# A change to a kernel

A Trainium2 kernel in raw Bass. Each change is traced through the code before it is run; then its result is given, and at the end why.

## The inputs

From the reference program:

~~~python
D_MODEL = 1024
BATCH = 1
SEQ = 1024
DEPTH = 2
CTX_LEN = 256
GRID_W = 64
MIX_W = D_MODEL
FOURIER_W = MIX_W // 4
FOURIER_GROUPS = 4
FOURIER_GD = FOURIER_W // FOURIER_GROUPS
POOL_W = MIX_W // 4
POOL_WINDOWS = (2, 4, 8, 16)
POOL_GD = POOL_W // len(POOL_WINDOWS)
ATTN_W = MIX_W - FOURIER_W - POOL_W
QK_DIM = 64
V_DIM = 2 * QK_DIM
N_HEADS = ATTN_W // V_DIM
QK_W = N_HEADS * 2 * QK_DIM
Q_BLOCK = 128
ROPE_THETA = 10000.0
EPS = 1e-6
A_OFF = 0
B_OFF = A_OFF + FOURIER_W
Q_OFF = B_OFF + POOL_W
K_OFF = Q_OFF + QK_W
V_OFF = K_OFF + QK_W
G_OFF = V_OFF + ATTN_W
IN_W = G_OFF + MIX_W
DEPTH_2 = 1
CHUNK = 64
SUB = 16
N_SUB = CHUNK // SUB
A_HEADS = 8
A_DK = 128
A_KEY = A_HEADS * A_DK
A_DV = D_MODEL // A_HEADS
B_HEADS = 4
B_KEY = D_MODEL // 2
B_DK = B_KEY // B_HEADS
B_DV = D_MODEL // B_HEADS
B_RANK = 16
B_GATE_NORM = 16.0
C_HEADS = 8
C_DK = 128
C_KEY = C_HEADS * C_DK
C_DV = D_MODEL // C_HEADS
C_CONV = 4
C_QKV = 2 * C_KEY + D_MODEL
D_FF = 4 * D_MODEL
def setup_inputs(seed=0):
    out = dict(first_inputs(seed))
    for name, value in second_inputs(seed + 1).items():
        if name != "x":
            out[name + "_2"] = value
    return out
def setup_inputs(seed=0):
    import zlib
    import numpy as np
    out = dict(_drawn_inputs(seed))
    spreads = {}
    factors = {'qk_norm_g': 8.0, 'lam_vecs': 2.81, 'subln_g': 3.789}
    for name, (base, spread) in spreads.items():
        noise = np.random.default_rng([zlib.crc32(name.encode()), seed]).standard_normal(out[name].shape)
        drawn = base * np.exp(spread * noise) if base else spread * noise
        out[name] = jnp.asarray(drawn.astype(out[name].dtype))
    for name, factor in factors.items():
        out[name] = (out[name] * factor).astype(out[name].dtype)
    return out
~~~

## The kernel

This version passes the check below. Parts that the changes do not touch are left out, as marked.

~~~python
from contextlib import ExitStack, contextmanager
import math
import concourse.bass as bass
import concourse.mybir as mybir
F32 = mybir.dt.float32
F32R = mybir.dt.float32r
ALU = mybir.AluOpType
ACT = mybir.ActivationFunctionType
AX = mybir.AxisListType
P = 128
D = 1024
KD = D // P
SEQ, CTX = 1024, 256
# ... lines 14 to 17 left out
CH = 512
# ... lines 19 to 41 left out
    before = nc.snapshot_sems()
# ... lines 43 to 45 left out
def modulations(C):
    nc, ins = C.nc, C.ins
    NCH = 3 * D // CH
    NB = 4
    N = DEPTH * NCH
    with ExitStack() as st:
        sb = lambda n, s: st.enter_context(nc.sbuf_tensor(f"m_{n}", s, F32))
        sem = lambda n: nc.alloc_semaphore(f"m_{n}")
# ... lines 54 to 80 left out
        block = st.enter_context(nc.Block())
# ... lines 82 to 126 left out
        def _(pool):
            pool.memset(C.minus_half[:], -0.5)
            for q, n in enumerate(NORMED):
                pool.memset(C.n_eps[:, q], n * EPS)
            pool.memset(C.ones[:], 1.0)
            pool.memset(C.zero_shift[:], 0.0)
        @block.scalar
        def _(act):
            act.wait_ge(s_c, 32)
            act.activation(sc[:], cT[:], ACT.Silu).then_inc(s_sc, 1)
            act.wait_ge(s_lp, 1)
            act.activation(ls[:, :, 2:4], ls[:, :, 0:2], ACT.Exp).then_inc(s_le, 1)
            act.wait_ge(s_narrow, 32)
            act.copy(C.narrow_hi[:], narrow[:]).then_inc(s_hi, 1)
        @block.tensor
        def _(pe):
            def turn(l):
                pe.wait_ge(s_ev, NCH * l + 4)
                if l == 0:
                    pe.wait_ge(s_id, 16)
                for j in range(16):
                    mm = pe.transpose(psT[:, l, j, :], mrow[:, l, j * P:(j + 1) * P], C.ident[0:2, 0:2])
                mm.then_inc(s_T, 1)
            pe.wait_ge(s_sc, 1)
            for n in range(N):
                l, j = n // NCH, n % NCH
                pe.wait_ge(s_w[n % NB], 16 * (n // NB + 1))
                if n >= NB:
                    pe.wait_ge(s_ev, n - NB + 1)
                for k in range(KD):
                    mm = pe.matmul(ps[0:2, n % NB, :], sc[:, k, :], w[:, n % NB, k, :], start=(k == 0), stop=(k == KD - 1))
                mm.then_inc(s_mm, 1)
                if j == 4:
                    turn(l)
# ... lines 161 to 198 left out
def norm_project(C, tag, x_in, norms, segs, gains=(), next_loads=None):
    nc, ins = C.nc, C.ins
    NB = 8
    SG = 4
    KH = KD // 2
    with ExitStack() as st:
        sb = lambda n, s, dt=F32: st.enter_context(nc.sbuf_tensor(f"{tag}_{n}", s, dt))
        sem = lambda n: nc.alloc_semaphore(f"{tag}_{n}")
# ... lines 207 to 209 left out
        stg = sb("stg", [P, SG, CH])
        XB = 4
# ... lines 212 to 218 left out
        pt = ps[:, NB - 2:NB, :].rearrange("p b (k n) -> p (b k) n", n=P)
# ... lines 220 to 224 left out
        s_eA = sem("taken_by_act")
        s_eD = sem("taken_by_dve")
        s_st = [sem(f"stored{q}") for q in range(SG)]
# ... lines 228 to 237 left out
        s_gn = sem("gain_multiplied")
        s_on = sem("head_gains_loaded")
        block = st.enter_context(nc.Block())
# ... lines 241 to 258 left out
        def _(pe):
# ... lines 260 to 305 left out
            for x, s in enumerate(plan):
                per, group = s["per"], s["group"]
                with pe.Fori(1 if x == 0 else 0, s["steps"]) as i:
                    for b in range(group):
                        c = s["c0"] + group * i + b
                        for kh in range(2):
                            pe.wait_ge(s_wl[kh], c + 1)
                            for j in range(per):
                                u = b * per + j
                                if kh == 0:
                                    base = (s["n0"] - s["dist"]) // 2 + (group * per // 2) * i
                                    pe.wait_ge(s_eA if u % 2 == 0 else s_eD, base + u // 2 + 1 + NB // 2)
# ... lines 318 to 343 left out
        def wait_taken(eng, s, i, u):
            gp = s["group"] * s["per"]
            eng.wait_ge(s_mm, s["n0"] + gp * i + u + 1)
            eng.wait_ge(s_st[u % SG], 16 * (s["n0"] // SG + (gp // SG) * i + u // SG + 1))
        @block.scalar
        def _(act):
            act.sem_inc(s_eA, NB // 2)
# ... lines 351 to 353 left out
            def take(s, i, u):
                wait_taken(act, s, i, u)
                act.activation(stg[:, u % SG, :], ps[:, u, :], s["act"] or ACT.Copy, scale=0.5 if s["act"] == ACT.Tanh else 1.0).then_inc(s_eA if u % 2 == 0 else s_eD, 1)
# ... lines 357 to 363 left out
            def shape(i):
# ... lines 365 to 368 left out
                for k in range(KH):
                    e = act.activation(full[:, i % 2, k, :], pt[:, k, :], ACT.Identity,
                                       bias=C.shift[:, r, k:k + 1], scale=C.scale[:, r, k:k + 1])
# ... lines 372 to 385 left out
        def _(pool):
            def root(i):
                pool.wait_ge(s_ms, i + 1)
                inverse_root(C, pool, rs[:, i:i + 1], ms[:, i:i + 1], D).then_inc(s_rs, 1)
            def rest(i):
                t = normed[i][0]
                pool.wait_ge(s_hA, i + 1)
                pool.tensor_tensor(part(C.lo, 0, t), full[:, i % 2, 0:KH], part(C.hi, 0, t), ALU.subtract).then_inc(s_lA, 1)
            root(0)
            root(1)
            for i in range(NN):
                rest(i)
                for n in squared(i):
                    root(n)
            if gains:
                pool.wait_ge(s_on, 16 * len(gains))
                for on, _ in gains:
                    pool.tensor_scalar(on[:], on[:], 0.5, None, ALU.mult)
                pool.drain()
            for s in plan:
                if s["gain"] is not None:
                    n = s["gain"].shape[-1]
                    with pool.Fori(0, s["chunks"]) as i:
                        for u in range(NB):
                            pool.wait_ge(s_eA if u % 2 == 0 else s_eD, s["n0"] // 2 + (NB // 2) * i + u // 2 + 1 + NB // 2)
                            x = stg[:, u % SG, :].rearrange("p (h n) -> p h n", n=n)
                            pool.tensor_tensor(x, x, s["gain"].unsqueeze(1).to_broadcast([P, CH // n, n]), ALU.mult).then_inc(s_gn, 1)
        @block.vector
        def _(dve):
# ... lines 415 to 418 left out
            def take(s, i, u):
                wait_taken(dve, s, i, u)
                dve.tensor_copy(stg[:, u % SG, :], ps[:, u, :]).then_inc(s_eD, 1)
# ... lines 422 to 452 left out
        def _(sp):
            for q in range(SG):
                sp.sem_inc(s_st[q], 16)
# ... lines 456 to 474 left out
            def step(s, i, b, target, chunk):
# ... lines 476 to 479 left out
                for j in range(s["per"]):
                    u = b * s["per"] + j
                    gp = s["group"] * s["per"]
                    if s["gain"] is not None:
                        sp.wait_ge(s_gn, s["g0"] + gp * i + u + 1)
                    else:
                        sp.wait_ge(s_eA if u % 2 == 0 else s_eD, s["n0"] // 2 + (gp // 2) * i + u // 2 + 1 + NB // 2)
# ... lines 487 to 492 left out
                    sp.dma_start(dst, stg[:, u % SG, :]).then_inc(s_st[u % SG], 16)
# ... lines 494 to 496 left out
            for q, s in enumerate(plan):
# ... lines 498 to 500 left out
                for part, a, z in ((0, 0, cut), (1, cut, whole)):
# ... lines 502 to 505 left out
                    if next_loads and (q == 0 or part == 0):
                        for x in range(SG):
                            sp.wait_ge(s_st[x], 16 * ((s["n0"] + z * group * s["per"]) // SG + 1))
# ... lines 509 to 515 left out
            for q in range(SG):
                sp.wait_ge(s_st[q], 16 * (total // SG + 1))
def seven_products(C, x_in, first, groups, gains):
    nc, ins = C.nc, C.ins
    NB, SG, XB = 8, 4, 4
# ... lines 521 to 523 left out
    NQ = len(groups)
    NU = UN * NQ
    with ExitStack() as st:
        sb = lambda n, s, dt=F32, k=st: k.enter_context(nc.sbuf_tensor(f"p2_{n}", s, dt))
        sem = lambda n: nc.alloc_semaphore(f"p2_{n}")
# ... lines 529 to 532 left out
        stg = sb("stg", [P, SG, CH])
# ... lines 534 to 544 left out
        wh, wl = (xh[4], xh[3]), (xl[4], xl[3])
        plain = (R21, R22)
# ... lines 547 to 552 stand in the diff
        s_wh = [sem(f"plain_hi{h}") for h in range(2)]
        s_wl = [sem(f"plain_lo{h}") for h in range(2)]
        s_half = sem("plain_half_done")
        s_mm = sem("plain_unit_done")
        s_eA = sem("plain_taken_by_act")
        s_eD = sem("plain_taken_by_dve")
        s_st = [sem(f"stored{q}") for q in range(SG)]
# ... lines 560 to 582 left out
        s_pm = sem("set_done")
        s_U = sem("partial_copied")
# ... lines 585 to 590 stand in the diff
        squared = lambda i: [n for n in ((2,), (3, 4), (i + 3,))[min(i, 2)] if n < NT]
        PLAIN = 2 * NB
        OUTS = ((2, 0, 0), (4, 0, 1), (5, 1, 1), (6, 1, 0))
        out_n = lambda q, i, j: PLAIN + 16 * q + 4 * [o[0] for o in OUTS].index(i) + j
        added = {1: 0, 2: 4, 3: 8, 4: 12, 5: 16, 6: 24}
        ADDS = 28
        n_act = [0]
# ... lines 598 to 604 stand in the diff
            if g["kind"] == "token":
                return g["out"][(j + 4 * a) * P:(j + 4 * a + 1) * P, b * CH:(b + 1) * CH]
            return g["out"][b * CH + j * P:b * CH + (j + 1) * P, a * CH:(a + 1) * CH]
        @block.sync
        def _(sp):
# ... lines 610 to 616 left out
            def load_block(q, b):
                v = groups[q]["w"].rearrange("(k p) n -> p k n", p=P)
                sp.dma_start(raw[:, b], v[:, (b // 2) * KH:(b // 2 + 1) * KH, (b % 2) * CH:(b % 2 + 1) * CH]).then_inc(s_R[b], 16)
# ... lines 620 to 635 stand in the diff
                load(kh, 0)
            for i in range(2, 6):
# ... lines 638 to 649 left out
            for b in range(2, 4):
                sp.wait_ge(s_wl[b - 2], 2)
# ... lines 652 to 658 stand in the diff
                    for b, units in freed:
                        if q + 1 < NQ:
                            sp.wait_ge(s_lo, UN * q + units)
                            load_block(q + 1, b)
            for b in range(SG):
                sp.wait_ge(s_st[b], 16 * ((PLAIN + 16 * NQ) // SG))
        @block.tensor
        def _(pe):
            def plain_product(kh, j):
                for k in range(KH):
                    kk = kh * KH + k
                    for q, (a, b) in enumerate(((xh, wh), (xh, wl), (xl, wh))):
                        mm = pe.matmul(ps[:, j, :], part(a, kh, j)[:, k, :], b[kh][:, k, :], start=(kk == 0 and q == 0), stop=(kk == KD - 1 and q == 2))
                return mm
            def turn(i):
# ... lines 674 to 677 left out
                for k in range(KD):
                    mm = pe.transpose(pt[:, k, :], xs(i)[:, k * P:(k + 1) * P], C.ident[:])
# ... lines 680 to 702 left out
            def second_chunk():
                for kh in range(2):
                    pe.wait_ge(s_wl[kh], 2)
                    for j in range(NB):
                        if kh == 0:
                            pe.wait_ge(s_eA if j % 2 == 0 else s_eD, j // 2 + 1)
# ... lines 709 to 713 left out
            def narrow_product():
                for h in range(2):
                    pe.wait_ge((s_eA, s_eD)[h], 4 + 2 + 1)
# ... lines 717 to 721 left out
            def bank_free(q, i, j):
                n = NOPS * q + i - 2
                if n == -2:
                    pe.wait_ge((s_eA, s_eD)[j % 2], 4 + j // 2 + 1)
                elif n == -1:
                    pe.wait_ge((s_eA, s_eD)[j % 2], 4 + 2 + j // 2 + 1)
                    pe.wait_ge(s_eA, 8 + 2)
# ... lines 729 to 735 left out
            for q in range(NQ):
                token = groups[q]["kind"] == "token"
# ... lines 738 to 762 left out
        def _(act):
# ... lines 764 to 766 left out
            def take(c, u):
                n = NB * c + u
                act.wait_ge(s_mm, n + 1)
                if n >= SG:
                    act.wait_ge(s_st[u % SG], 16 * (n // SG))
                act.copy(stg[:, u % SG, :], ps[:, u, :]).then_inc(s_eA, 1)
# ... lines 773 to 776 left out
            def shape(i):
# ... lines 778 to 780 left out
                for k in range(KH):
                    e = act.activation(full[:, i % 2, k, :], pt[:, k, :], ACT.Copy, scale=C.mix_scale[:, 0, k:k + 1])
# ... lines 783 to 802 left out
                    act.wait_ge(s_C, ADDS * (q - 1) + added[5] + 2 * j + 1)
                act.copy(U1[:, j, :], ps[:, 4 * (q % 2) + j, :]).then_inc(s_U, 1)
# ... lines 805 to 811 stand in the diff
                shape(i)
                if i == 0:
# ... lines 814 to 833 left out
            for h in range(2):
                act.wait_ge(s_n, h + 1)
                act.copy(C.low[0:2 * RANK, h * CH:(h + 1) * CH], ps[0:2 * RANK, 4 + h, :]).then_inc(s_eA, 1)
            sum_hi(4, 6, T[:])
            for g in range(NU):
                q, i, u = g // UN, g % UN // 2, g % 2
                unit_hi(g + 2)
                if u == 1:
                    for j in range(4):
                        if i == 0:
                            partial(q, j)
                        elif groups[q]["act"] and i in (2, 4, 5, 6):
                            activated(q, i, j)
        @block.gpsimd
        def _(pool):
            def root(i):
                pool.wait_ge(s_ms, i + 1)
                inverse_root(C, pool, rs[:, i:i + 1], ms[:, i:i + 1], D).then_inc(s_rs, 1)
            def rest(i):
                pool.wait_ge(s_hA, i + 1)
                pool.tensor_tensor(part(xl, 0, i), full[:, i % 2, 0:KH], part(xh, 0, i), ALU.subtract).then_inc(s_lA, 1)
            root(0)
            root(1)
            for i in range(NT):
                rest(i)
                for n in squared(i):
                    root(n)
            pool.wait_ge(s_on, 16 * len(gains))
            for on, _ in gains:
                pool.tensor_scalar(on[:], on[:], 0.5, None, ALU.mult)
            pool.drain()
            for q in range(NQ):
                gain = groups[q]["gain"]
                if gain is not None:
                    n = gain.shape[-1]
                    for k in range(16):
# ... lines 870 to 875 stand in the diff
                dve.wait_ge(s_wh[kh], c + 1)
                dve.tensor_tensor(wl[kh][:], plain[kh], wh[kh][:], ALU.subtract).then_inc(s_wl[kh], 1)
            def take(c, u):
                n = NB * c + u
                dve.wait_ge(s_mm, n + 1)
                if n >= SG:
                    dve.wait_ge(s_st[u % SG], 16 * (n // SG))
                dve.tensor_copy(stg[:, u % SG, :], ps[:, u, :]).then_inc(s_eD, 1)
# ... lines 884 to 888 left out
            def shape(i):
                dve.wait_ge(s_T, i + 1)
                for k in range(KH, KD):
                    e = dve.tensor_scalar(full[:, i % 2, k, :], pt[:, k, :], C.mix_scale[:, 0, k:k + 1], None, ALU.mult)
# ... lines 893 to 928 left out
            def joined(q, i, j):
# ... lines 930 to 935 left out
                else:
                    n = out_n(q, i, j)
                    dve.wait_ge(s_st[n % SG], 16 * (n // SG))
                    to = stg[:, n % SG, :]
                dve.tensor_tensor(to, (U2 if i in (3, 6) else U1)[:, j, :], product, ALU.add).then_inc(s_C, 1)
                if i == 5:
                    dve.tensor_tensor(U2[:, j, :], U2[:, j, :], product, ALU.add).then_inc(s_C, 1)
# ... lines 943 to 959 left out
            sub, add = ALU.subtract, ALU.add
            chain(T[:], (xh[0][:], None), (xh[6][:], sub), (xl[0][:], add), (xl[6][:], sub)).then_inc(s_sum, 1)
            sum_lo(1, 5, T[:])
            chain(U1[:], (xh[6][:], None), (xh[2][:], add), (xl[6][:], add), (xl[2][:], add)).then_inc(s_sum, 1)
# ... lines 964 to 966 left out
            chain(T[:], (xh[1][:], None), (U2[:], sub), (xl[1][:], add)).then_inc(s_sum, 1)
# ... lines 968 to 1003 left out
        sb = lambda n, s: st.enter_context(nc.sbuf_tensor(f"f{l}_{n}", s, F32))
# ... lines 1005 to 1009 left out
    sem = lambda n: nc.alloc_semaphore(f"f{l}_{n}")
# ... lines 1011 to 1038 left out
def prepare(C, l, F):
# ... lines 1040 to 1043 left out
    with ExitStack() as st:
        sem = lambda n: nc.alloc_semaphore(f"f{l}_{n}")
# ... lines 1046 to 1049 left out
        py = lambda d: ps[:, d % 2, :]
# ... lines 1051 to 1053 left out
        pn = lambda c: ps[:, 2 + c, 0:1]
        pr = lambda t: ps[:, t % 2, 0:FW]
        pt = lambda n: ps[:, 4 + 2 * (n % 2):6 + 2 * (n % 2), :].rearrange("p b (k n) -> p (b k) n", n=P)
# ... lines 1057 to 1078 left out
        s_st = sem("rows_stored")
        block = st.enter_context(nc.Block())
# ... lines 1081 to 1088 left out
        def _(sp):
            def load_qk(n):
                if n >= NR:
                    sp.wait_ge(s_free, n - NR + 1)
                a, z = cols(n)
                sp.dma_start(raw[:, n % NR, a:z], C.p_dram[n * P:(n + 1) * P, Q0 + a:Q0 + z]).then_inc(s_raw[n % NR], 16)
            F.load_dft(sp, 1)
            sp.wait_ge(s_z, 2)
            for g in range(4):
                o = QK * (g % 2)
                sp.dma_start(wfb[o:o + QK, g // 2, o:o + QK], ins["w_fourier"][l, g]).then_inc(s_wd, 16)
                sp.dma_start(wpb[o:o + QK, g // 2, o:o + QK], ins["w_pool"][l, g]).then_inc(s_wd, 16)
            sp.dma_start(band[:], ins["t_band"]).then_inc(s_tab, 16)
            sp.dma_start(flip[:], ins["t_flip"]).then_inc(s_tab, 16)
            sp.dma_start(psc[:].rearrange("p a b -> p (a b)"), ins["pool_scale"][l].partition_broadcast(P)).then_inc(s_tab, 16)
            if not last:
                for g in range(2):
                    sp.dma_start(dftc[:, g], ins["t_dft_c"][g].rearrange("(k p) n -> p k n", p=P)).then_inc(s_dftc, 16)
            for n in range(3, NTA):
                load_qk(n)
            for t in outs:
                sp.wait_ge(s_oc, at[t] + 1)
                sp.dma_start(C.mix_dram[t * P:(t + 1) * P, :], mixf[:, t, :]).then_inc(s_st, 16)
            sp.wait_ge(s_st, 16 * tiles)
# ... lines 1113 to 1303 left out
        def _(pool):
            pool.memset(wfb[:], 0.0).then_inc(s_z, 1)
            pool.memset(wpb[:], 0.0).then_inc(s_z, 1)
            def roots(n):
                a, z = cols(n)
                pool.wait_ge(s_ms, n + 1)
                inverse_root(C, pool, rs[:, n % 2, a // QK:z // QK], ss[:, n % 2, a // QK:z // QK], QK).then_inc(s_rs, 1)
            pool.memset(ytx[:, 1, :, CH:CH + 1], 0.0).then_inc(s_z, 1)
            for n in range(2):
                roots(n)
            pool.wait_ge(s_tab, 64)
            pool.wait_ge(s_wd, 16 * 8)
            pool.tensor_tensor(wpb[:], wpb[:], psc[:], ALU.mult).then_inc(s_wp, 1)
            for n in range(2, NTA):
                roots(n)
# ... lines 1319 to 1373 left out
def attention_out(C, l, x_in, x_out):
# ... lines 1375 to 1379 left out
    with ExitStack() as st:
        sb = lambda n, s, dt=F32: st.enter_context(nc.sbuf_tensor(f"a{l}_{n}", s, dt))
        sem = lambda n: nc.alloc_semaphore(f"a{l}_{n}")
# ... lines 1383 to 1404 left out
        gate = sb("gate", [P, D])
# ... lines 1406 to 1438 left out
        block = st.enter_context(nc.Block())
# ... lines 1440 to 1454 left out
        def _(sp):
# ... lines 1456 to 1478 left out
            sp.dma_start(gate[:], C.gate_dram[l][0].partition_broadcast(P)).then_inc(s_gate, 16)
            for t in range(tiles):
# ... lines 1481 to 1483 left out
                if t == NT - 1 and tiles > NT:
                    sp.dma_start(gate[:], C.gate_dram[l][1].partition_broadcast(P)).then_inc(s_gate, 16)
# ... lines 1486 to 1490 left out
        def _(pe):
            def scores(n):
# ... lines 1493 to 1497 left out
                pe.matmul(scc(0), lhs(0), rhs(0, SEQ, SEQ + CTX), start=True, stop=True).then_inc(s_c, 1)
# ... lines 1499 to 1504 left out
                pe.matmul(scc(1), lhs(1), rhs(1, SEQ, SEQ + CTX), start=True, stop=True).then_inc(s_s, 1)
# ... lines 1506 to 1624 left out
        def _(pool):
            for t in range(tiles):
                pool.wait_ge(s_ms, t + 1)
                inverse_root(C, pool, rs[:, t % 2, :], ms[:, t % 2, :], DV).then_inc(s_rs, 1)
        @block.vector
        def _(dve):
# ... lines 1631 to 1648 left out
            def combine(n):
# ... lines 1650 to 1663 left out
                dve.scalar_tensor_tensor(pr[:, b, 0, z], pr[:, b, 1, z], ri[:, b, 2:3], pr[:, b, 0, z],
                                         ALU.mult, ALU.add).then_inc(s_d, 1)
# ... lines 1666 to 1669 left out
            def sums(t):
# ... lines 1671 to 1673 left out
                dve.tensor_reduce(ms[:, t % 2, :], sq[:].rearrange("p (h n) -> p h n", h=HEADS), AX.X, ALU.add).then_inc(s_ms, 1)
                dve.drain()
            def gated(t):
# ... lines 1677 to 1695 left out
            def update(t, half):
# ... lines 1697 to 1700 left out
                dve.tensor_tensor(up[:], po, gate[:, c], ALU.mult).then_inc(s_up, 1)
# ... lines 1702 to 1739 left out
C_QKV, C_A, C_G, MERGE, N_IN = 7184, 10256, 10272, 11296, 14368
RANK = 16
T_AQ, T_AF, T_BQ, T_BK, T_C = 0, 1024, 2048, 2560, 3072
N_AI, N_AG, N_BV, N_BG, N_CG, N_M = 0, 1024, 2048, 3072, 4096, 5120
def small_projections(C):
    nc, ins = C.nc, C.ins
    BH = B_HEADS
    with ExitStack() as st:
        sb = lambda n, s: st.enter_context(nc.sbuf_tensor(f"s_{n}", s, F32))
        sem = lambda n: nc.alloc_semaphore(f"s_{n}")
        low = C.low[0:2 * RANK, :]
        pc = st.enter_context(nc.psum_tensor("s_pc", [P, NT, 2 * RANK], F32))
        pg = st.enter_context(nc.psum_tensor("s_pg", [P, 4, CH], F32))
        s_c = sem("ab_done")
# ... lines 1754 to 1762 stand in the diff
                    if h == 1:
                        pe.wait_ge((s_gA, s_gD)[c % 2], c // 2 + 1)
                    pe.matmul(pg[:, c, :], C.wg[:, c * P:(c + 1) * P], low[0:RANK, h * CH:(h + 1) * CH],
                              start=True, stop=True).then_inc(s_g, 1)
                if h == 0:
                    for t in range(NT):
                        mm = pe.transpose(pc[:, t, :], low[:, t * P:(t + 1) * P], C.ident[0:2 * RANK, 0:2 * RANK])
                    mm.then_inc(s_c, 1)
        @block.scalar
        def _(act):
            for h in range(2):
                for c in range(0, BH, 2):
                    act.wait_ge(s_g, BH * h + c + 1)
                    act.activation(C.gk[:, c, h * CH:(h + 1) * CH], pg[:, c, :], ACT.Identity, bias=C.bg[:, c:c + 1]).then_inc(s_gA, 1)
        @block.vector
        def _(dve):
            for h in range(2):
                for c in range(1, BH, 2):
                    dve.wait_ge(s_g, BH * h + c + 1)
                    dve.tensor_scalar(C.gk[:, c, h * CH:(h + 1) * CH], pg[:, c, :], C.bg[:, c:c + 1], None,
                                      ALU.add).then_inc(s_gD, 1)
            dve.wait_ge(s_c, 1)
            dve.tensor_copy(C.ab[:], pc[:, :, RANK:2 * RANK])
def gated_linear(C):
# ... lines 1787 to 1790 left out
    NB = LV + 2
# ... lines 1792 to 1803 left out
    with ExitStack() as st:
        sb = lambda n, s, dt=F32: st.enter_context(nc.sbuf_tensor(f"g_{n}", s, dt))
        sem = lambda n: nc.alloc_semaphore(f"g_{n}")
# ... lines 1807 to 1837 left out
        s_in = [sem(f"head_loaded{b}") for b in range(3)]
# ... lines 1839 to 1861 left out
        s_st = [sem(f"head_stored{b}") for b in range(2)]
        block = st.enter_context(nc.Block())
        exps_at = lambda m: (8 + 2 * m, 9 + 2 * m) if m < 4 else (m + 12,) if m + 12 < M else ()
        slots, x_slot, t_slot = 0, [0] * M, [0] * H
        for kind, i in ([("t", 0)] + [("x", p) for p in range(4)] + [("t", 1)] + [("x", p) for p in range(4, 8)]):
# ... lines 1867 to 1881 left out
        def _(sp):
            def load(n):
# ... lines 1884 to 1886 left out
                if first(n):
                    sp.dma_start(q[:, b, :], C.pt_dram[T_AQ + n * P:T_AQ + (n + 1) * P, :]).then_inc(s_in[b], 16)
                else:
                    r = (n - A_HEADS) * P
                    sp.dma_start(q[:, b, :], C.pt_dram[T_BQ + r:T_BQ + r + P, :]).then_inc(s_in[b], 16)
                    sp.dma_start(k[:, b, :], C.pt_dram[T_BK + r:T_BK + r + P, :]).then_inc(s_in[b], 16)
# ... lines 1893 to 1896 left out
            def load_v(n):
# ... lines 1898 to 1901 left out
                sp.dma_start(v[:, n % 2, :, 0:dv], C.pn_dram[:, v0:v0 + dv].rearrange("(c p) n -> p c n", p=P)).then_inc(s_v[n % 2], 16)
            def store(n):
# ... lines 1904 to 1906 left out
                sp.dma_start(o_dram[:, j * dv:(j + 1) * dv].rearrange("(c p) n -> p c n", p=P),
                             o[:, n % 2, :, 0:dv]).then_inc(s_st[n % 2], 16)
# ... lines 1909 to 1927 left out
            for b in range(2):
                sp.wait_ge(s_st[b], 16 * (H // 2))
        @block.scalar
        def _(act):
            def log_term(n, step):
# ... lines 1933 to 1942 left out
                else:
                    act.drain()
                    act.activation(x, x, ACT.Ln, bias=1.0).then_inc(s_ln, 1)
            def queries_keys(n):
# ... lines 1947 to 1950 left out
                else:
                    act.wait_ge(s_in[b], in_loads[n])
# ... lines 1953 to 1957 left out
            def exps(p):
# ... lines 1959 to 1963 left out
                act.activation(X[:, hf % RING, :, j * P:(j + 1) * P].rearrange("p l (c t) -> p l c t", t=TC),
                               px[:, u % 2].rearrange("p c (l t) -> p l c t", t=TC), ACT.Exp,
                               scale=1.0 if first(n) else 1.0 / 16.0).then_inc(s_Et, 1)
# ... lines 1967 to 2005 left out
            for m in range(M):
# ... lines 2007 to 2013 left out
                if c == 0 and n >= 2:
                    act.wait_ge(s_st[n % 2], 16 * (n // 2))
# ... lines 2016 to 2023 left out
        def _(dve):
# ... lines 2025 to 2046 left out
            def state_factors(hf, step):
                n, x = hf // 2, X[:, hf % RING]
                t = slice((hf % 2) * HP * P, (hf % 2 + 1) * HP * P)
                if step == 0:
                    dve.wait_ge(s_Et, x_slot[HP * hf + HP - 1] + 1)
                    dve.wait_ge(s_in[n % 3], in_loads[n])
# ... lines 2053 to 2058 left out
            def mask(m):
# ... lines 2060 to 2064 left out
                dve.tensor_reduce(am[:, m % 2], products[:].rearrange("p l t -> p t l"), AX.X, ALU.add).then_inc(s_am, 1)
            def states(m):
# ... lines 2067 to 2072 left out
                for c in range(2):
# ... lines 2074 to 2078 left out
                    else:
                        dve.scalar_tensor_tensor(to, S[:, (2 * m + c) % SR, 0:dv], el[:, hf % RING, 2 * j + c:2 * j + c + 1],
                                                 pS(c, dv), ALU.mult, ALU.add).then_inc(s_Sc, 1)
# ... lines 2082 to 2107 left out
        def _(pool):
            def roots(n):
                pool.wait_ge(s_oc, NP * (n + 1))
                inverse_root(C, pool, rs[:, n % 2, :], ss[:, n % 2, :], width(n)).then_inc(s_rs, 1)
            for hf in range(NH):
                if hf >= 4 and hf % 2 == 0:
                    roots(hf // 2 - 2)
                n, x = hf // 2, X[:, hf % RING]
                t = slice((hf % 2) * HP * P, (hf % 2 + 1) * HP * P)
                pool.wait_ge(s_Et, x_slot[HP * hf + HP - 1] + 1)
                pool.wait_ge(s_in[n % 3], in_loads[n])
                pool.wait_ge(s_qk, n + 1)
                for lev in range(LV):
                    f = lambda ap: ap.rearrange("p (n a s) -> p n a s", a=2, s=1 << lev)
                    for a, factor in ((0, k), (1, q)):
                        e = pool.tensor_tensor(f(x[:, lev])[:, :, a, :], f(x[:, lev])[:, :, a, :], f(factor[:, n % 3, t])[:, :, a, :], ALU.mult)
                e.then_inc(s_X, 1)
            roots(H - 2)
            roots(H - 1)
# ... lines 2127 to 2231 left out
def gated_delta(C):
# ... lines 2233 to 2238 left out
    with ExitStack() as st:
        sb = lambda n, s: st.enter_context(nc.sbuf_tensor(f"d_{n}", s, F32))
        sem = lambda n: nc.alloc_semaphore(f"d_{n}")
# ... lines 2242 to 2286 left out
        s_st = [sem(f"head_stored{b}") for b in range(2)]
        block = st.enter_context(nc.Block())
# ... lines 2289 to 2298 left out
        def _(sp):
            sp.dma_start(causal[:], ins["t_causal"]).then_inc(s["tables"], 16)
            sp.dma_start(turned[:], ins["t_levels64_t"]).then_inc(s["tables"], 16)
            sp.dma_start(al[:, 0], ins["gdn_a_log_2"][0].partition_broadcast(P)).then_inc(s["tables"], 16)
            sp.dma_start(al[:, 1], ins["gdn_dt_bias_2"][0].partition_broadcast(P)).then_inc(s["tables"], 16)
            sp.dma_start(cr[:], ins["gdn_conv_2"][0].rearrange("j (s p) -> (j s) p", p=P)).then_inc(s["tables"], 16)
            def load(h):
                for q in range(3):
                    r0 = T_C + q * D + h * P
                    sp.dma_start(raw[:, q, PAD:PAD + SEQ], C.pt_dram[r0:r0 + P, :]).then_inc(s["raw"], 16)
            def stores(h):
                sp.wait_ge(s["o_normed"], h + 1)
                sp.dma_start(C.o_dram[2][:, h * CK:(h + 1) * CK].rearrange("(c p) n -> p c n", p=P), o[:, h % 2]).then_inc(s_st[h % 2], 16)
            load(0)
            sp.wait_ge(s["conv"], 1)
            sp.wait_ge(s["conv_v"], 1)
            load(1)
            sp.dma_start(C.w_out[:], ins["w_out_2"][0].rearrange("(k p) n -> p k n", p=P)).then_inc(C.s_w_out, 16)
            for h in range(H):
                if h + 2 < H:
                    sp.wait_ge(s["conv"], h + 2)
                    sp.wait_ge(s["conv_v"], h + 2)
                    load(h + 2)
                if h >= 2:
                    stores(h - 2)
            for h in range(H - 2, H):
                stores(h)
            for b in range(2):
                sp.wait_ge(s_st[b], 16 * (H // 2))
        @block.scalar
        def _(act):
# ... lines 2330 to 2350 left out
            def rows(g, bank):
# ... lines 2352 to 2514 left out
        def _(dve):
# ... lines 2516 to 2562 left out
            def square_sums(g):
                dve.wait_ge(s["qk_squared"], g + 1)
                dve.tensor_reduce(ss[:], sq[:], AX.X, ALU.add).then_inc(s["sums"], 1)
# ... lines 2566 to 2610 left out
            def state(h, c):
                if c < NS:
# ... lines 2613 to 2615 left out
                    else:
                        dve.scalar_tensor_tensor(S[:, (c + 1) % 2], S[:, c % 2], sc[:, 1, h, c:c + 1], ps[:, 2, 0:CK],
                                                 ALU.mult, ALU.add).then_inc(s["S_ready"], 1)
# ... lines 2619 to 2676 left out
        def _(pe):
# ... lines 2678 to 2687 left out
            def rows(g, bank):
# ... lines 2689 to 2802 left out
            for h in range(H + 1):
# ... lines 2804 to 2815 left out
                for lev in range(1, LEVELS):
# ... lines 2817 to 2824 left out
                    elif further and lev == 3:
                        rows(h + 2, 6)
# ... lines 2827 to 2842 left out
                if h < H:
                    pe.wait_ge(s["XY_ready"], NX * (h + 1))
                    pe.wait_ge(s["kparts"], h + 1)
                    for c in range(NCK):
                        mm = pe.matmul(chunk(0, c), kb[:, h % 2, c], Y[:, h % 2, c], start=True, stop=True)
# ... lines 2848 to 2855 stand in the diff
    TT = CH // P
    RING = 6
    NW = 2 * UC
    with ExitStack() as st:
        sbk = lambda k, n, s, dt=F32: k.enter_context(nc.sbuf_tensor(f"z_{n}", s, dt))
        sem = lambda n: nc.alloc_semaphore(f"z_{n}")
# ... lines 2862 to 2868 stand in the diff
            junk = sbk(sy, "junk", [P, D])
            xs = sbk(sy, "xs", [P, D])
            ypost = sbk(sy, "ypost", [P, D])
        wh = sbk(st, "wh", [P, 2, KH * CH], F32R)
        wl = sbk(st, "wl", [P, 2, KH * CH], F32R)
        uT = sbk(st, "uT", [P, FT, CH])
        uh = sbk(st, "uh", [P, 2, CH], F32R)
        ul = sbk(st, "ul", [P, 2, CH], F32R)
# ... lines 2877 to 2883 stand in the diff
        row = lambda q: uT[:, 2 * q:2 * q + 2, :].rearrange("p a b -> p (a b)")
        fjunk, fmo = row(0), (row(1), row(2))
# ... lines 2886 to 2888 left out
        pt, pn = blocks(0), (blocks(2), blocks(6))
# ... lines 2890 to 2893 left out
        s_in = [[sem(f"branch{j}_loaded{b}") for b in range(2)] for j in range(NJ)]
# ... lines 2895 to 2930 left out
        block = st.enter_context(nc.Block())
        wu = ins["w_up_2"][0].rearrange("(k p) n -> p k n", p=P)
        wd = ins["w_down_2"][0].rearrange("(k p) n -> p k n", p=P)
        HT = NT // 2
        Q = UC * TT
        NF = FT - 2
        @block.sync
        def _(sp):
# ... lines 2939 to 2946 stand in the diff
            def weights(b, n):
                half, m = n // NW, n % NW
# ... lines 2949 to 2996 left out
        def _(pe):
# ... lines 2998 to 3046 left out
            def down_tile(f, t, h):
                b, k = f % 4 // 2, f % 2
                cols, rows = slice(k * D + h * CH, k * D + (h + 1) * CH), slice(t * P, (t + 1) * P)
# ... lines 3050 to 3102 left out
        def _(act):
            def take_y(t):
# ... lines 3105 to 3107 left out
                act.copy(yT[:, t % 2], pt).then_inc(s_Tc, 1)
# ... lines 3109 to 3114 left out
            def norm_rows(t):
                rows = (xs[:], xs2)[t // HT]
# ... lines 3117 to 3119 left out
                act.activation(rows, C.x_sb[:, t, :], ACT.Square, accum_out=nms[:, t % 2, 0:1]).then_inc(s_nm, 1)
                act.wait_ge(s_nr, t + 1)
                act.activation(rows, C.x_sb[:, t, :], ACT.Copy, scale=nms[:, t % 2, 1:2]).then_inc(s_nx, 1)
# ... lines 3123 to 3202 left out
        def _(pool):
            def norm_root(t):
                pool.wait_ge(s_nm, t + 1)
                inverse_root(C, pool, nms[:, t % 2, 1:2], nms[:, t % 2, 0:1], D).then_inc(s_nr, 1)
            for t in range(NT):
                pool.wait_ge(s_sm, t + 1)
                inverse_root(C, pool, ms2[:, t % 2, 1:2], ms2[:, t % 2, 0:1], D).then_inc(s_ss, 1)
                if 0 <= t - 1 < HT:
                    norm_root(t - 1)
            for t in range(HT, NT):
                norm_root(t)
            for half in range(2):
                for t in range(TT):
                    pool.wait_ge(s_ms, TT * half + t + 1)
                    inverse_root(C, pool, ms[:, t, 1:2], ms[:, t, 0:1], D).then_inc(s_rs, 1)
        @block.vector
        def _(dve):
# ... lines 3220 to 3228 stand in the diff
                        dve.tensor_tensor(y[:, b], g(b, j), o(b, j), ALU.mult)
                    else:
                        dve.tensor_tensor(g(b, j), g(b, j), o(b, j), ALU.mult)
                        dve.drain()
                        e = dve.tensor_tensor(y[:, b], y[:, b], g(b, j), ALU.add)
                e.then_inc(s_y, 1)
            def tail_y(t):
# ... lines 3236 to 3240 left out
                dve.tensor_tensor(C.x_sb[:, t, :], C.x_sb[:, t, :], mo[:], ALU.add).then_inc(s_xf, 1)
            def norm_lo(t):
                dve.wait_ge(s_nc, t + 1)
                rows = slice(t * P, (t + 1) * P)
                for k in range(KD):
                    e = dve.scalar_tensor_tensor(lo[:, k, rows], pn[0][:, k, :], C.mlp_scale[:, 0, k:k + 1], hi[:, k, rows],
# ... lines 3247 to 3273 left out
            for half in range(2):
# ... lines 3275 to 3295 left out
                for t in range(TT):
# ... lines 3297 to 3300 left out
                    dve.tensor_tensor(x, x, fmo[t % 2], ALU.add).then_inc(s_fx, 1)
                if half == 0:
                    weights(1, NW)
def second_block(C, out, x_in):
    nc, ins = C.nc, C.ins
    C.pt_dram = nc.dram_tensor("pt_dram", (T_C + 3 * D, SEQ), F32, kind="Internal").ap()
    C.pn_dram = nc.dram_tensor("pn_dram", (SEQ, N_M + 3 * D), F32, kind="Internal").ap()
    C.o_dram = [nc.dram_tensor(f"o{b}_dram", (SEQ, D), F32, kind="Internal").ap() for b in "abc"]
    with ExitStack() as s2:
        sb = lambda n, shape, dt=F32, k=s2: k.enter_context(nc.sbuf_tensor(n, shape, dt))
        spare = sb("spare", [P, KD * D])
        C.gk = spare[:, 0:B_HEADS * SEQ].rearrange("p (h t) -> p h t", h=B_HEADS)
        C.normed = spare[:, B_HEADS * SEQ:].rearrange("p (b c n) -> p b c n", b=2, c=NCK)
        C.relu = spare[:, KD * CH:KD * CH + 2 * CH].rearrange("p (b n) -> p b n", b=2)
        C.w_out = spare[:].rearrange("p (k n) -> p k n", k=KD)
        C.raw = spare[:, 0:KD * CH].rearrange("p (b n) -> p b n", b=2)
        C.ab = sb("ab2", [P, NT, 2 * C_HEADS])
        at = KD * CH + 2 * CH
        C.post, C.xs2 = spare[:, at:at + D], spare[:, at + D:at + 2 * D]
        C.full = spare[:, at + 2 * D:at + 3 * D].rearrange("p (k n) -> p k n", k=KD)
        C.turned_dram = nc.dram_tensor("turned_dram", (P, KD, CH), F32, kind="Internal").ap()
# ... lines 3322 to 3338 stand in the diff
        with fresh_semaphores(nc):
            C.s_w_out = nc.alloc_semaphore("w_out_loaded")
            gated_delta(C)
            C.x_sb = sb("x_sb", [P, NT, D])
            closing(C, out)
def tables():
# ... lines 3345 to 3347 left out
    for name, n in (("t_dft_x", SEQ), ("t_dft_c", CTX)):
# ... lines 3349 to 3357 left out
    out["t_nyq"] = ((1.0 - 2.0 * (np.arange(P) % 2)) / np.sqrt(SEQ)).astype(f)[:, None]
# ... lines 3359 to 3361 left out
    for g, w in enumerate(WINDOWS):
# ... lines 3363 to 3367 left out
        for kind, (r, c) in enumerate(((0, 0), (1, 1), (3, 3), (0, 1), (1, 0))):
# ... lines 3369 to 3398 left out
    C = Shared()
    C.nc, C.ins = nc, ins
    C.x_dram = [nc.dram_tensor(f"x{l}_dram", (SEQ + CTX, D), F32, kind="Internal").ap() for l in range(DEPTH)]
# ... lines 3402 to 3406 left out
    C.p_dram = nc.dram_tensor("p_dram", (SEQ + CTX, INW), F32, kind="Internal").ap()
    with ExitStack() as st:
        sb = lambda n, s, k=st: k.enter_context(nc.sbuf_tensor(n, s, F32))
        C.ident = sb("ident", [P, P])
        C.minus_half = sb("minus_half", [P, 16])
        C.n_eps = sb("n_eps", [P, len(NORMED), 16])
        C.ones = sb("ones", [P, P])
        C.shifts = [sb(f"shift{l}", [P, 2, KD]) for l in range(DEPTH)]
        C.scales = [sb(f"scale{l}", [P, 2, KD]) for l in range(DEPTH)]
        C.neglams = [sb(f"neglam{l}", [P, 16])[:, 0:1] for l in range(DEPTH)]
        C.zero_shift = sb("zero_shift", [P, 2, KD])
        C.mix_scale = sb("mix_scale", [P, 2, KD])
        C.mlp_scale = sb("mlp_scale", [P, 2, KD])
        C.bg = sb("bg", [P, 16])
        C.wg = sb("wg", [RANK, B_HEADS * P])
        C.narrow_hi = st.enter_context(nc.sbuf_tensor("narrow_hi", [P, KD, 2 * RANK], F32R))
        C.narrow_lo = st.enter_context(nc.sbuf_tensor("narrow_lo", [P, KD, 2 * RANK], F32R))
        C.mix_dram = nc.dram_tensor("mix_dram", (SEQ + CTX, 2 * FW), F32, kind="Internal").ap()
        C.gate_dram = [nc.dram_tensor(f"gate{l}_dram", (2, D), F32, kind="Internal").ap() for l in range(DEPTH)]
# ... lines 3426 to 3438 left out
                                         dict(w=w, out=C.p_dram, kind="token", tiles=range(NT)),
                                         dict(w=w[:, c], out=C.p_dram[:, c], kind="token", tiles=range(NT, NTA))], next_loads=space.next_loads)
# ... lines 3441 to 3464 left out
~~~

## The check

Each version is built for the chip and then run in the instruction-level simulator with its race detector on. The run must end, and the outputs must be finite and agree with the reference within bounds. A version can fail by a data race, a semaphore race, a deadlock, NaN or inf, wrong values, a read of memory that it has not written, or a refusal by the build. The simulator fills memory that was never written with NaN and refuses most reads of bytes that still belong to an earlier tile.

## Change 1, to the kernel above

~~~diff
--- before.py
+++ after.py
@@ -547,6 +547,8 @@
         xt = lambda i: (U1, U2)[i % XB // 2][:, 2 * (i % 2):2 * (i % 2) + 2, :].rearrange("p a b -> p (a b)")
         xs = lambda i: T[:, 2 * (i % 2):2 * (i % 2) + 2, :].rearrange("p a b -> p (a b)")
         sq = C.low
+        gt = sb("gt", [P, CH])
+        gate = (C.low[:, 0:CH], C.low[:, CH:], gt[:])
         ps = st.enter_context(nc.psum_tensor("p2_ps", [P, NB, CH], F32))
         pt = ps[:, NB - 2:NB, :].rearrange("p b (k n) -> p (b k) n", n=P)
         s_raw = [sem(f"plain{h}_loaded") for h in range(2)]
@@ -585,6 +587,8 @@
         s_C = sem("partial_added")
         s_act = sem("activated")
         s_gn = sem("gain_multiplied")
+        s_low = sem("narrow_stored")
+        s_gl = [sem(f"gate_loaded{b}") for b in range(3)]
         block = st.enter_context(nc.Block())
         blk = lambda half, t: ((0, 1), (6, 2))[t // 4][half]
         part = lambda x, half, t: x[blk(half, t)][:, :, (t % 4) * P:(t % 4 + 1) * P]
@@ -598,7 +602,9 @@
         n_gain = [0]
         for g in groups:
             n_act.append(n_act[-1] + (16 if g["act"] else 0))
-            n_gain.append(n_gain[-1] + (16 if g["gain"] is not None else 0))
+            n_gain.append(n_gain[-1] + (16 if g["gain"] is not None or g["gate"] is not None else 0))
+        gated = [(q, i, j) for q in range(NQ) if groups[q]["gate"] is not None for i, _, _ in OUTS for j in range(4)]
+        gate_n = lambda q: 16 * sum(groups[x]["gate"] is not None for x in range(q))
         def where(q, i, j):
             g = groups[q]
             _, a, b = next(o for o in OUTS if o[0] == i)
@@ -620,16 +626,27 @@
             def store_plain(c, u):
                 sp.wait_ge(s_eA if u % 2 == 0 else s_eD, 4 * c + u // 2 + 1)
                 sp.dma_start(first["out"][u * P:(u + 1) * P, c * CH:(c + 1) * CH], stg[:, u % SG, :]).then_inc(s_st[u % SG], 16)
+            def load_gate(m):
+                q, i, j = gated[m]
+                _, a, b = next(o for o in OUTS if o[0] == i)
+                from_q = groups[q]["gate_from"]
+                for x in range(SG):
+                    sp.wait_ge(s_st[x], 16 * ((PLAIN + 16 * (from_q + 1)) // SG))
+                sp.dma_start(gate[m % 3], groups[q]["gate"][(j + 4 * a) * P:(j + 4 * a + 1) * P, b * CH:(b + 1) * CH]).then_inc(s_gl[m % 3], 16)
             def store(q, i, j):
                 n = out_n(q, i, j)
                 k = n - PLAIN - 16 * q
-                if groups[q]["gain"] is not None:
+                if groups[q]["gain"] is not None or groups[q]["gate"] is not None:
                     sp.wait_ge(s_gn, n_gain[q] + k + 1)
                 elif groups[q]["act"]:
                     sp.wait_ge(s_act, n_act[q] + k + 1)
                 else:
                     sp.wait_ge(s_C, ADDS * q + added[i] + (2 * j if i == 5 else j) + 1)
                 sp.dma_start(where(q, i, j), stg[:, n % SG, :]).then_inc(s_st[n % SG], 16)
+                if groups[q]["gate"] is not None:
+                    m = gate_n(q) + k + 3
+                    if m < len(gated):
+                        load_gate(m)
             for i in range(2):
                 load_x(i)
             for kh in range(2):
@@ -652,7 +669,13 @@
                 load_block(0, b)
             for u in range(NB):
                 store_plain(1, u)
+            sp.wait_ge(s_eA, 8 + 2)
+            sp.dma_start(C.low_dram, C.low[0:2 * RANK, :]).then_inc(s_low, 16)
             for q in range(NQ):
+                if groups[q]["gate"] is not None and gate_n(q) == 0:
+                    sp.wait_ge(s_low, 16)
+                    for m in range(3):
+                        load_gate(m)
                 for i, freed in ((2, ((1, 8), (3, 10))), (4, ((0, 12),)), (5, ((2, 14),)), (6, ())):
                     for j in range(4):
                         store(q, i, j)
@@ -805,7 +828,11 @@
             def activated(q, i, j):
                 x = stg[:, out_n(q, i, j) % SG, :]
                 act.wait_ge(s_C, ADDS * q + added[i] + (2 * j if i == 5 else j) + 1)
-                act.activation(x, x, groups[q]["act"], scale=0.5 if groups[q]["act"] == ACT.Tanh else 1.0).then_inc(s_act, 1)
+                e = act.activation(x, x, groups[q]["act"], scale=0.5 if groups[q]["act"] == ACT.Tanh else 1.0)
+                if groups[q]["gate"] is not None:
+                    act.drain()
+                    e = act.activation(x, x, ACT.Copy, bias=1.0)
+                e.then_inc(s_act, 1)
             square(0)
             square(1)
             for i in range(NT):
@@ -870,6 +897,13 @@
                         pool.wait_ge(s_act, n_act[q] + k + 1)
                         x = stg[:, (PLAIN + k) % SG, :].rearrange("p (h n) -> p h n", n=n)
                         pool.tensor_tensor(x, x, gain.unsqueeze(1).to_broadcast([P, CH // n, n]), ALU.mult).then_inc(s_gn, 1)
+                elif groups[q]["gate"] is not None:
+                    for k in range(16):
+                        m = gate_n(q) + k
+                        pool.wait_ge(s_act, n_act[q] + k + 1)
+                        pool.wait_ge(s_gl[m % 3], 16 * (m // 3 + 1))
+                        x = stg[:, (PLAIN + k) % SG, :]
+                        pool.tensor_tensor(x, x, gate[m % 3], ALU.mult).then_inc(s_gn, 1)
         @block.vector
         def _(dve):
             def split(kh, c):
@@ -1754,9 +1788,14 @@
         s_g = sem("logits_done")
         s_gA = sem("logits_taken_by_act")
         s_gD = sem("logits_taken_by_dve")
+        s_low = sem("low_loaded")
         block = st.enter_context(nc.Block())
+        @block.sync
+        def _(sp):
+            sp.dma_start(low, C.low_dram).then_inc(s_low, 16)
         @block.tensor
         def _(pe):
+            pe.wait_ge(s_low, 16)
             for h in range(2):
                 for c in range(BH):
                     n = BH * h + c
@@ -2848,8 +2887,7 @@
                     mm.then_inc(s["w"], 1)
 def closing(C, out):
     nc, ins = C.nc, C.ins
-    br = [N_AG, N_BG, N_CG]
-    NJ = len(br)
+    NJ = 3
     FT = FF // P
     UC = FF // CH
     KH = KD // 2
@@ -2862,7 +2900,7 @@
         hi = sbk(st, "hi", [P, KD, CH], F32R)
         lo = sbk(st, "lo", [P, KD, CH], F32R)
         with ExitStack() as sy:
-            ogm = sbk(sy, "ogm", [P, 2, 3, NJ, D])
+            ogm = sbk(sy, "ogm", [P, 2, 2, NJ, D])
             y = sbk(sy, "y", [P, 2, D])
             yT = sbk(sy, "yT", [P, 2, KD, P])
             mo = sbk(sy, "mo", [P, D])
@@ -2877,7 +2915,7 @@
         ms2 = sbk(st, "ms2", [P, 2, 2])
         nms = sbk(st, "nms", [P, 2, 2])
         ms = sbk(st, "ms", [P, TT, 2])
-        o, g, mg = (lambda b, j, i=i: ogm[:, b, i, j, :] for i in range(3))
+        o, g = (lambda b, j, i=i: ogm[:, b, i, j, :] for i in range(2))
         w = C.w_out
         raw = lambda b, n: uT[:, 12 + 4 * b:16 + 4 * b, :].rearrange("p a b -> p (a b)") if n == 0 else C.raw[:, b]
         relu, post, xs2, full = C.relu, C.post, C.xs2, C.full
@@ -2939,8 +2977,7 @@
             def load(t):
                 rows, b = slice(t * P, (t + 1) * P), t % 2
                 for j in range(NJ):
-                    sp.dma_start(g(b, j), C.pn_dram[rows, br[j]:br[j] + D]).then_inc(s_in[j][b], 16)
-                    sp.dma_start(mg(b, j), C.pn_dram[rows, N_M + j * D:N_M + (j + 1) * D]).then_inc(s_in[j][b], 16)
+                    sp.dma_start(g(b, j), C.pn_dram[rows, N_M + j * D:N_M + (j + 1) * D]).then_inc(s_in[j][b], 16)
                     sp.dma_start(o(b, j), C.o_dram[j][rows, :]).then_inc(s_in[j][b], 16)
             def load_x(t):
                 sp.dma_start(C.x_sb[:, t, :], C.x_dram[DEPTH - 1][t * P:(t + 1) * P, :]).then_inc(s_x[t % 2], 16)
@@ -3220,9 +3257,7 @@
             def merge(t):
                 b = t % 2
                 for j in range(NJ):
-                    dve.wait_ge(s_in[j][b], 48 * (t // 2 + 1))
-                    dve.scalar_tensor_tensor(g(b, j), mg(b, j), 1.0, g(b, j), ALU.add, ALU.mult)
-                    dve.drain()
+                    dve.wait_ge(s_in[j][b], 32 * (t // 2 + 1))
                     if j == 0:
                         if t >= 2:
                             dve.wait_ge(s_T, t - 1)
@@ -3322,17 +3357,18 @@
         with fresh_semaphores(nc):
             with ExitStack() as s3:
                 C.spare, C.low = spare, sb("low", [P, SEQ], F32, s3)
+                C.low_dram = nc.dram_tensor("low_dram", (2 * RANK, SEQ), F32, kind="Internal").ap()
                 C.onorm = [sb(f"onorm{j}", [P, D // h], F32, s3) for j, h in enumerate((A_HEADS, B_HEADS, C_HEADS))]
                 w = ins["w_in_2"][0]
                 pt, pn = C.pt_dram, C.pn_dram
-                token = lambda a, c, act=None, gain=None: dict(w=w[:, a:a + D], out=pn[:, c:c + D], kind="token", act=act, gain=gain)
+                token = lambda a, c, act=None, gain=None: dict(w=w[:, a:a + D], out=pn[:, c:c + D], kind="token", act=act, gain=gain, gate=None)
                 silu = lambda j: dict(act=ACT.Silu, gain=C.onorm[j][:])
-                channel = lambda a, r, act=None: dict(w=w[:, a:a + D], out=pt[r:r + D, :], kind="channel", act=act, gain=None)
+                channel = lambda a, r, act=None: dict(w=w[:, a:a + D], out=pt[r:r + D, :], kind="channel", act=act, gain=None, gate=None)
                 seven_products(C, x_in, token(A_I, N_AI),
                                [channel(A_Q, T_AQ, ACT.Silu), channel(A_F, T_AF), channel(B_Q, T_BQ), token(B_V, N_BV), token(B_G, N_BG, **silu(1))]
                                + [channel(C_QKV + D * i, T_C + D * i) for i in range(3)]
                                + [token(C_G, N_CG, **silu(2)), token(A_G, N_AG, **silu(0))]
-                               + [token(MERGE + D * i, N_M + D * i, ACT.Tanh) for i in range(3)],
+                               + [dict(token(MERGE + D * i, N_M + D * i, ACT.Tanh), gate=pn[:, c:c + D], gate_from=f) for i, (c, f) in enumerate(((N_AG, 9), (N_BG, 4), (N_CG, 8)))],
                                list(zip(C.onorm, ("hgrn_onorm_2", "gla_onorm_2", "gdn_onorm_2"))))
                 small_projections(C)
             gated_linear(C)
~~~

### Trace

1. Hunks in order.
- `gt`, [P, CH], 2 KiB per partition. `gate` is three slots: the two halves of `C.low`, and `gt`.
- New semaphores `s_low` and `s_gl[0..2]`.
- `n_gain` counts gated groups. New `gated` list and `gate_n`.
- sync: `load_gate`, a changed wait in `store`, a store of `C.low` rows 0:32 to `low_dram`, and a prologue of three gate loads.
- scalar: `activated` gains a drain and a Copy with bias 1.0.
- gpsimd: an `elif` branch multiplies `stg` by the gate.
- `small_projections`: `low` is reloaded from DRAM, and tensor waits 16.
- `closing`: `br` and `mg` go, `ogm` shrinks from [P,2,3,NJ,D] to [P,2,2,NJ,D], two loads per branch, wait 32, and the first merge op and its drain go.
- `second_block`: `low_dram`, the `gate` keys, `gate_from` 9, 4, 8.

2. Do the group indices match? The list is A_Q 0, A_F 1, B_Q 2, B_V 3, B_G 4, C_QKV 5 to 7, C_G 8, A_G 9, merges 10 to 12. `(N_AG, 9), (N_BG, 4), (N_CG, 8)` agrees. `dict(token(...), gate=...)` overrides `gate=None`, and every other group carries the key.

3. Is the gate read from DRAM after its store has landed? For from_q 9, PLAIN = 16, (16+160)//4 = 44, so each `s_st[x]` must reach 704. Stores 0..175 put exactly 44 on each slot, and group 10's stores are issued after the prologue's `load_gate(0)`. The Trainium skill's page on DMA says that only the full count means landed, and all four slots are waited on. From 4 gives 384 and from 8 gives 640, both already passed. Rows `(j + 4 * a)` and columns `b * CH` equal those of `where`. Ordered.

4. Gate slots. Load m goes to slot m%3 and is that slot's (m//3+1)-th: m=0 gives 16, m=3 gives 32, m=47 gives 256 on slot 2. Load m+3 is issued after `sp.wait_ge(s_gn, n_gain[q] + k + 1)`, so the product of m has finished reading. n_gain[10] is 48 after groups 4, 8 and 9. For m=0 the store waits for 49, the first gated increment. For m=47 it waits for 80+15+1 = 96, the last. No slot has two loads in flight. The bound `m < len(gated)` ends it at 48.

5. Can sync and gpsimd wait on each other? gpsimd needs `s_act` and `s_gl`. The first three loads precede all group 10 stores, and load k+3 follows store k, which needs only gate k. The 704 waits need group 9 stores, already issued. There is no cycle.

6. Is `C.low` free for gates? scalar increments `s_eA` four times per chunk, then twice for the narrow copies, so 8+2 covers both. `sp.wait_ge(s_low, 16)` puts the DRAM store's read before the first gate load. `sq` writes are earlier norm work. In `small_projections` the reload fills rows 0:32 before tensor's first read, through `pe.wait_ge(s_low, 16)`.

7. Is the activation right? Tanh in place, `act.drain()`, then Copy with bias 1.0 gives 1+tanh. The increment sits on the last instruction. The operands are SBUF fp32. ScalarE computes func(scale*in+bias). gpsimd multiplies two SBUF operands, which is legal. The product (1+tanh)*g is what the removed merge op computed. Values agree.

8. Space for `gt`: 2 KiB more, but the allocations of lines 529 to 544 are left out, so the total cannot be formed.

9. `closing` merge. Two loads of 16 per branch per tile: 32*(t//2+1) is 32 at t=0 and 128 at t=7. At j=0, y = g*o reads only loaded data, so the removed drain guarded nothing that remains. For j=1 and 2 the drain before the add also covers the earlier write of `y`. Sound.

10. What else does the smaller `ogm` move? It lives in `sy`, which closes before `wh`, `wl`, `uT`, `uh` and `ul` are allocated, so these overlay the same bytes. Offsets in KiB from the start of the region:
- Before: ogm 0-72, y 72-80, yT 80-88, mo 88-92, junk 92-96, xs 96-100, ypost 100-104.
- After: ogm 0-48, y 48-56, yT 56-64, mo 64-68, junk 68-72, xs 72-76, ypost 76-80.
- Overlay, unchanged: wh 0-16, wl 16-32, uT 32-96, uh 96-100, ul 100-104.
The old sums are both 104, so the overlay had been fitted exactly.

11. Which early writes fall there? `raw = lambda b, n: uT[:, 12 + 4 * b:16 + 4 * b, :]... if n == 0 else C.raw[:, b]`. A row of uT is 2 KiB. raw(0,0) is 32+24 = 56 to 64, and raw(1,0) is 64 to 72. Before, both lay in the tail of `ogm` (b=1 occupied 36-72), free once the last merge had finished. Now raw(0,0) is exactly `yT`, and raw(1,0) is exactly `mo` and `junk`.

12. When is raw(b,0) loaded? The wait is in lines left out. What the printed lines show is why n == 0 has its own place: `C.raw` is spare[0:KD*CH], which `C.w_out` also occupies, so `C.raw` cannot be filled while output products still read the weights. The uT place permits an earlier load. A wait fitted to `ogm` is one on the merges (`s_y`). After merge 7, tensor still transposes y, scalar does `act.copy(yT[:, t % 2], pt)`, tensor reads yT, and `tail_y` reads `mo`. No hunk changes the weight load's wait or the rows 12 to 20.

13. Could program order protect it? The load is a DMA, and the tail of the last tile is on tensor, scalar and vector. Only a semaphore on the tail would order them. The unseen wait might be late enough, and that is the remaining doubt.

14. Weighing. The gate pipeline, its counts and the values close. The fault likely to be met is in `closing`: first weight blocks loaded by DMA into bytes that now belong to `yT`, `mo` and `junk` while the last tiles use them. The forecast is a data race reported there, with the hidden wait as the uncertainty.

Verdict before the run: it fails with a data race (chance of passing: 30 in 100).

### Result

The version read memory that it had not written, or went out of bounds.

~~~text
RuntimeError: Attempt to read data for sbuf tensor z_yT (id: 254) accessed memory that's potentially conflicting with
  - z_uT (line 2898, 
~~~

## Trying a fix

Steps 10 and 11 found it: `z_yT` (id 254) is read where `z_uT` (the message, cut there, names the `sbk` line 2898) overlays it at 56-64 KiB. The repair tried here restores the offsets; allocating `ogm` at 72 KiB also keeps `wh` and `wl` off its second half.

~~~diff
--- before.py
+++ after.py
@@ -2901,5 +2901,5 @@
         lo = sbk(st, "lo", [P, KD, CH], F32R)
         with ExitStack() as sy:
-            ogm = sbk(sy, "ogm", [P, 2, 2, NJ, D])
+            ogm = sbk(sy, "ogm", [P, 2, 3, NJ, D])
             y = sbk(sy, "y", [P, 2, D])
             yT = sbk(sy, "yT", [P, 2, KD, P])
~~~

Every tensor in `sy` returns to its old offset, so `raw(0, 0)` and `raw(1, 0)` fall in the tail of `ogm` again, and the total is the old 104 KiB. The accessors `o` and `g` use only the first two of three parts, and the merge keeps its count of 32. The run had already reached `closing`, so the gate pipeline passed its ordering checks; its values are still uncompared. That leaves a small risk. Chance of passing: 88 in 100.

The patched version passed the check.

The run confirms that the old `ogm` size removes the refused read, and the values, uncompared before, now agree within the bounds; the patched version was not run on a chip. It cures the fault by giving each buffer its old bytes, without added waits. It gives up the smaller `ogm`: a third of it stays unused. The rows in `raw` are another place to mend: with the smaller `ogm`, rows 24 to 31 of `uT` lie at 80 to 96 KiB, past the end of `ypost`. That was not run, and it holds only if no left-out line uses those rows while the first weight blocks are in them.

## Why change 1 failed

The deciding rule comes from the check's text: most reads of bytes that still belong to another tensor are refused. Before the change, both early weight blocks fell in the `b=1` half of `ogm`, which is dead after the last merge, so a load there met no later reader.

A chip (not run) would likely be harmed: the load likely lands before the last output product has read its operand. The Trainium skill's page on DMA says that DMA engines do not wait on semaphores, so only a wait on the issuing queue, for that last reader or for something ordered after it, could hold the load back. The wait that the load does have stands in lines left out. That the load comes before the last read of `yT` is inferred from the message, which names `z_yT` and `z_uT`, and from the run that passed with the old offsets.

The trace in hindsight. Steps 10 to 12 hold on recount. The wrong turn is in step 14. Step 13 says "Only a semaphore on the tail would order them", which is sound, and step 14 turns that into "a data race reported there". It was assumed without checking that the race detector would speak first. The two tensors are separately named and share bytes, so once the load comes first in the simulated order, a read of the older tensor while its bytes still belong to the newer one can meet the refusal that the check's text announces. That pointed to a refused read as well as a race before the run.

The risks closed in steps 2 to 7 and 9 (gate slots, `s_gn` counts, `low_dram`, merge waits) stand unchanged in the patched version, which passes. The space for `gt`, left open in step 8, was enough. The clash of `raw(1, 0)` with `mo` and `junk` is removed as well: `mo` returns to 88 KiB and `junk` to 92.

To carry over. When a buffer in a closed allocation scope shrinks, recompute the offsets of everything after it against the tensors that reuse the bytes, and check who uses them late. If differently named tensors then meet, expect the checker's ownership refusal as well as a race.
